# A change to a kernel

A Trainium2 kernel in raw Bass. Each change is traced through the code before it is run; then its result is given, and at the end why.

## The inputs

From the reference program:

~~~python
D_MODEL = 1024
BATCH = 1
SEQ = 512
DEPTH = 2
N_EVEN = (DEPTH + 1) // 2
N_ODD = DEPTH // 2
D_PLE = 256
D_FF = 4 * D_MODEL
DN_ALPHA = (2.0 * DEPTH) ** 0.25
DN_BETA = (8.0 * DEPTH) ** -0.25
LN_EPS = 1e-5
NEG = -1e30
A_HEADS = 4
A_DH = D_MODEL // 8
A_W = A_HEADS * A_DH
A_CONV = 4
A_CHUNK = 64
B_HEADS = 8
B_DH = 64
B_W = B_HEADS * B_DH
B_KV = 2
B_HPG = B_HEADS // B_KV
B_KVW = B_KV * B_DH
B_CMP_LEN = 32
B_CMP_STRIDE = 16
B_CMP_HID = 128
B_SEL_BLK = 64
B_SEL_N = 16
B_WIN = 512
B_QBLK = 64
C_HEADS = 8
C_DN = 128
C_DR = 64
C_DV = 128
C_QL = 512
C_KVL = 256
C_IDX_HEADS = 8
C_IDX_DH = 64
C_IDX_DR = 32
C_TOPK = 256
C_QBLK = 128
ROPE_BASE = 10000.0
EVEN_SIZES = (A_W, A_W, A_W, A_W, A_HEADS, A_HEADS, B_W, B_KVW, B_KVW, B_KVW, B_KVW, B_KVW, B_KVW, 3 * B_HEADS)
ODD_SIZES = (C_QL, C_KVL, C_DR, C_IDX_DH, C_IDX_HEADS)
D_MIX = D_MODEL
CHUNK = 128
A_GROUPS = 4
A_WIDTH = D_MIX // 4
A_HEAD = A_WIDTH // A_GROUPS
B_GROUPS = 4
B_WIDTH = D_MIX // 4
CONV_W = 3
def setup_inputs(seed=0):
    out = dict(first_inputs(seed))
    for name, value in second_inputs(seed + 1).items():
        if name != "x":
            out[name + "_2"] = value
    return out
def setup_inputs(seed=0):
    import zlib
    import numpy as np
    out = dict(_drawn_inputs(seed))
    spreads = {}
    factors = {'e_a_i_b': 8.0,
     'e_a_norm': 8.0,
     'e_b_cmp_pos': 8.0,
     'e_b_cmp_w1': 5.015,
     'e_b_cmp_w2': 2.897,
     'e_b_g_b': 8.0,
     'o_q_norm': 8.0,
     'o_kv_norm': 8.0,
     'o_ik_g': 8.0,
     'o_ik_b': 8.0}
    for name, (base, spread) in spreads.items():
        noise = np.random.default_rng([zlib.crc32(name.encode()), seed]).standard_normal(out[name].shape)
        drawn = base * np.exp(spread * noise) if base else spread * noise
        out[name] = __import__('jax').numpy.asarray(drawn.astype(out[name].dtype))
    for name, factor in factors.items():
        out[name] = (out[name] * factor).astype(out[name].dtype)
    return out
~~~

## The kernel

This version passes the check below. Parts that the changes do not touch are left out, as marked.

~~~python
from contextlib import ExitStack
import numpy as np
import concourse.bass as bass
from concourse import mybir
F = mybir.dt.float32
R = mybir.dt.float32r
B = mybir.dt.bfloat16
I32 = mybir.dt.int32
ACT = mybir.ActivationFunctionType
ALU = mybir.AluOpType
AX = mybir.AxisListType.X
T, D, DFF, DFF2 = 512, 1024, 4096, 2816
NT = T // 128
# ... lines 14 to 26 left out
FINAL = 13
# ... lines 28 to 31 left out
    def at(self, *name):
        if self.known is None:
            return None
        sem, value = self.known[name]
        return sem, self.sems[sem], value
# ... lines 37 to 40 left out
    def inc(self, *names):
        self.n += self.step
        for name in names:
            self.values.counted[name] = (self.name, self.n)
        return self.sem, self.step
# ... lines 46 to 53 left out
    def wait_ge(self, event):
        if event is None:
            return
        name, sem, value = event
        if value > self.passed.get(name, 0):
            self.eng.wait_ge(sem, value)
            self.passed[name] = value
class Ring:
    def __init__(self, nc):
        self.bank = [nc.alloc_psum_tensor(f"bank{i}", [128, 512], F) for i in range(8)]
        self.place, self.tenant, self.queue = {}, [None] * 8, list(range(8))
    def take(self, key, keep=False):
        b = self.queue.pop(0)
        before, self.tenant[b], self.place[key] = self.tenant[b], key, b
        if not keep:
            self.queue.append(b)
        return before
    def drop(self, key):
        self.queue.append(self.place[key])
    def of(self, key):
        return self.bank[self.place[key]]
class Slots:
    def __init__(self, plan, split):
        self.plan, self.split, self.i, self.ahead = plan, split, 0, 0
# ... lines 78 to 81 left out
    def get(self, tag, later=0):
        assert self.plan[self.i + later].tag == tag, (self.plan[self.i + later].tag, tag)
        self.prepare()
        return self.i + later
    def done(self, n=1):
        self.i += n
# ... lines 88 to 94 left out
class Handover:
    def __init__(self, stats, mean, scale, turn, turned):
        self.stats, self.mean, self.scale, self.turn_, self.turned_ = stats, mean, scale, turn, turned
        self.kind, self.round, self.half, self.pending, self.moved = None, 0, set(), set(), set()
    def next(self, kind):
        self.kind, self.round = kind, self.round + 1
    def updated(self, tt, c):
        if c == 512 and tt:
            self.finish(tt - 1)
        if c == 512 and tt == NT - 1:
            for first in (0, 1):
                if first in self.moved:
                    self.turned(first)
        self.stats(tt, c)
        if c != 512:
            return
        if self.kind == "none":
            self.pending.add(tt)
            return
        self.mean(tt)
        self.half.add(tt)
        if self.kind == "ln" or tt == NT - 1:
            self.finish(tt)
    def finish(self, tt):
        if tt in self.half:
            self.half.remove(tt)
            if self.kind == "rms" and tt - 2 in self.pending:
                self.turned(tt - 2)
            self.scale(tt)
            self.pending.add(tt)
    def turn(self, tt):
        self.finish(tt)
        if tt in self.pending and self.kind != "final":
            self.pending.remove(tt)
            self.turn_(tt)
            self.moved.add(tt)
    def turned(self, tt):
        self.turn(tt)
        if tt in self.moved:
            self.moved.remove(tt)
            self.turned_(tt)
# ... lines 136 to 148 left out
class Unit:
    def __init__(self, key, f0, n):
        self.key, self.f0, self.n = key, f0, n
        self.loads, self.items = {}, {}
    def quarter(self, f, tt):
# ... lines 154 to 156 left out
        self.n, self.view, self.halves, self.before, self.after = n, view, halves, before, after
        self.unit, self.name, self.items = None, None, []
class Item:
    def __init__(self, tag, load, halves, before, k0, kn, low, unit=None, p=None):
        self.tag, self.load, self.halves, self.before, self.k0, self.low, self.unit, self.p = tag, load, halves, before, k0, low, unit, p
        self.cols = (kn - k0, load.view.shape[2])
class Plan:
    def __init__(self):
        self.loads, self.items, self.raw_at, self.split_at, self.pair, self.half = [], [], {}, {}, 0, 0
        self.wide, self.after, self.share = False, None, 0
# ... lines 167 to 175 left out
        before = [self.raw_at[x] for x in halves if x in self.raw_at]
# ... lines 177 to 180 left out
    def item(self, tag, load, n, k0, kn, low, unit=None, p=None):
        if n == 2:
            self.half += self.half % 2
        halves = [(self.half + i) % 4 for i in range(n)]
        self.half = (self.half + n) % 4
        before = sorted({self.split_at[x] for x in halves if x in self.split_at})
# ... lines 187 to 191 left out
        pair, nk = self.pairs(1)[0], view.shape[1]
        load = self.load(view, [2 * pair, 2 * pair + 1])
        share, self.share = share or self.share > 0, max(0, self.share - 1)
# ... lines 195 to 198 left out
    def halves(self, tag, view):
# ... lines 200 to 203 left out
    def units(self, tag, keys, start=False):
        units, loaded = [], set()
        for key, view, f0, n in keys:
            u = Unit(key, f0, n)
            pair = self.pairs(2)
            c = f0 * 128
            for name, k, h, half in (("11", 0, 0, 2 * pair[0]), ("21", 4, 0, 2 * pair[1]), ("12", 0, 1, 2 * pair[0] + 1),
                                     ("22", 4, 1, 2 * pair[1] + 1)):
                u.loads[name] = (view[:, k:k + 4, c + 128 * n * h:c + 128 * n * (h + 1)], [half])
            units.append(u)
        for i, p in product_order(len(units)):
            u = units[i]
            if i not in loaded:
                loaded.add(i)
                for name in ("11", "21", "12", "22"):
                    u.loads[name] = self.load(*u.loads[name])
                    self.loads[u.loads[name]].name, self.loads[u.loads[name]].unit = name, u
            host = {1: "11", 2: "21", 3: "22", 4: "21", 5: "11", 6: "11", 7: "12"}[p]
            low = "pool" if p in ON_POOL and not (start and (i == 0 or p == 2)) else "dve"
            u.items[p] = self.item(tag, u.loads[host], 1, 0, 4, low, u, p)
        return units
def weight_plan(I):
    plan, blocks = Plan(), {}
# ... lines 227 to 233 left out
        nk = v.shape[1]
# ... lines 235 to 256 left out
        parts = chunks(DFF // 128)
        plan.wide, plan.after = True, ("even", "odd")[i]
# ... lines 259 to 266 left out
        plan.wide = i == 1
    def plan_glu(g, u, d, l, which):
        vg, vu, vd = kview(g, l), kview(u, l), kview(d, l)
        parts = gated_chunks(DFF2 // 128)
        plan.wide = True
# ... lines 272 to 280 left out
        plan.wide = (l, which) == (0, 2)
# ... lines 282 to 288 left out
    add_fm("o_uv", kview("o_w_uv"), 0, 1024, 512)
    add_tm("o_out", kview("o_w_out", 0), 0, D, True)
    plan_mlp(1)
    for l in range(2):
        plan_glu("ffn1_w_gate_2", "ffn1_w_up_2", "ffn1_w_down_2", l, 1)
# ... lines 294 to 299 stand in the diff
        plan_glu("ffn2_w_gate_2", "ffn2_w_up_2", "ffn2_w_down_2", l, 2)
    return plan, blocks
class Kit:
    pass
def memory(nc, k):
# ... lines 305 to 307 left out
    k.idb, k.mv, k.rs = sb("idb", [128, 128], B), sb("mv", [128, 16, 2]), sb("rs", [128, 16])
# ... lines 309 to 314 left out
    k.con, k.st = sb("con", [128, C_N]), sb("st", [128, 16, 2, 6])
# ... lines 316 to 319 left out
    k.gb = sb("gb", [128, 2, D])
# ... lines 321 to 428 left out
    k.made = Signal(nc, v, "s_made")
# ... lines 430 to 442 left out
    at = h % 2 * HALF + EDGE
# ... lines 444 to 453 left out
def quarter(x, unit, c, base):
# ... lines 455 to 457 left out
def tensor_program(nc, k):
    pe, M, at, made, ring, con = Engine(nc.tensor), nc.tensor, k.at, k.made, k.ring, k.con
    xh, xl, ident, idb, cmb = k.xh, k.xl, k.ident, k.idb, k.cmb
    x = (xh, xl)
    slots = Slots(k.plan.items, lambda j: None)
    def take(key, keep=False):
        before = ring.take(key, keep)
        if before is not None:
            pe.wait_ge(at("free", before))
        return ring.of(key)
    def mm3(o, lh, ll, rh, rl, start, stop, more=False):
        M.matmul(o, lh, rh, start=start, stop=False, skip_group_check=more)
        M.matmul(o, lh, rl, start=False, stop=False, skip_group_check=more)
        return M.matmul(o, ll, rh, start=False, stop=stop, skip_group_check=more)
    def weights(j):
        pe.wait_ge(at("lo", j))
        if k.plan.items[j].low == "both":
            pe.wait_ge(at("lov", j))
# ... lines 476 to 485 stand in the diff
            i.then_inc(*made.inc(("made", (*key, f))))
    def turned(tt):
        pe.wait_ge(at("xl", ho.round, tt))
    ho = Handover(lambda tt, c: None, lambda tt: None, lambda tt: None, turn, turned)
    def fm_product(j, m, bank, key, src, cols, nk, need, last):
        per = k.plan.items[j].cols[0]
        for kk in range(nk):
            if kk % per == 0:
                wh, wl = weights(j + kk // per)
            if need:
                pe.wait_ge(at(*need(kk)))
# ... lines 497 to 503 left out
    def fm(tag, keys, src, nk=8, need=None):
# ... lines 505 to 529 left out
    def units(tag, blocks, first):
        for i, p in product_order(len(blocks)):
            u = blocks[i]
            j = slots.get(tag)
            wh, wl = weights(j)
            if first and p in (3, 5, 6, 7):
                pe.wait_ge(at("operand", ho.round, p))
            if p in (6, 7, 3):
                pe.wait_ge(at("snap", u.key, {6: 1, 7: 6, 3: 5}[p]))
            elif p == 4:
                pe.wait_ge(at("sum", u.key, "22"))
            key = ("bank", u.key, {5: "b", 3: "b", 2: "c"}.get(p, "a"))
            bank = take(key, p != 2) if p in (1, 5, 2) else ring.of(key)
            hi, lo = k.wide.x[p]
            for m in range(u.n):
                for kk in range(4):
                    ins = mm3(bank[:, m * 256:m * 256 + 256], wh[:, kk, m * 128:m * 128 + 128], wl[:, kk, m * 128:m * 128 + 128],
                              hi[:, kk, :], lo[:, kk, :], p in (1, 5, 2) and m + kk == 0, (m, kk) == (u.n - 1, 3), True)
            ins.then_inc(*made.inc(("product", u.key, p), ("used", j)))
            if p in (3, 4):
                ring.drop(key)
# ... lines 551 to 556 stand in the diff
            ho.turned(tt)
        s = slice(tt * 128, tt * 128 + 128)
        for kk in range(*kr):
            if need:
                pe.wait_ge(at(*need(kk, tt)))
            i = mm3(bank[:, 0:n], src[0][:, kk, s], src[1][:, kk, s], wh[:, kk - kr[0], :], wl[:, kk - kr[0], :],
                    kk == 0, kk == nk - 1)
        names = [("made", key)] if kr[1] == nk else []
        if last:
            names.append(("used", j))
        if names:
            i.then_inc(*made.inc(*names))
    def tm(tag, name, c0, c1, src, nk=8, need=None, early=False, turns=True, after=None, turn_after=1, pairs=False, during=None):
        for c in range(c0, c1, 512):
            n = min(512, c1 - c)
            key = [(*name, c, tt) for tt in range(NT)]
            if pairs and c == c0:
                parts = k_items(nk)
                for tts in ((0, 1), (2, 3)):
                    for p, kr in enumerate(parts):
                        j = slots.get(tag, 0 if tts[0] else p)
                        for tt in tts:
                            if p == 0:
                                take(key[tt], True)
                            tm_part(j, kr, ring.of(key[tt]), key[tt], tt, src, nk, need, n, turns, tt == NT - 1)
                            if kr[1] == nk:
                                ring.drop(key[tt])
                        if tts[0]:
                            slots.done()
                        elif p < 2:
                            ho.turn(2 + p)
# ... lines 588 to 594 stand in the diff
                            if p == 0:
                                take(key[tt], True)
                            tm_part(j, kr, ring.of(key[tt]), key[tt], tt, src, nk, need, n, last=tt == 3)
                            if kr[1] == nk:
                                ring.drop(key[tt])
                                if after:
                                    after(tt, c)
                        if tts[-1] == 3:
                            slots.done()
                            if p == turn_after:
                                ho.finish(1)
# ... lines 606 to 611 stand in the diff
                for tt in range(NT):
                    if kr[0] == 0:
                        take(key[tt], True)
                    tm_part(j, kr, ring.of(key[tt]), key[tt], tt, src, nk, need, n, turns, tt == NT - 1)
                    if kr[1] == nk:
                        ring.drop(key[tt])
                        if after:
                            after(tt, c)
                    elif during:
                        during(kr[0], tt)
# ... lines 622 to 624 left out
    def fm_units(tag, keys, src, nk=8):
# ... lines 626 to 632 left out
    def tm_units(tag, name, n, src, nk=8, need=None):
        j = slots.get(tag)
        wh, wl = weights(j)
        for tt in range(NT):
# ... lines 637 to 639 left out
            for kk in range(nk):
                if need:
                    pe.wait_ge(at(*need(kk)))
                i = mm3(bank[:, 0:n], src[0][:, kk, s], src[1][:, kk, s], wh[:, kk, 0:n], wl[:, kk, 0:n], kk == 0, kk == nk - 1)
            i.then_inc(*made.inc(("made", key), *([("used", j)] if tt == NT - 1 else [])))
# ... lines 645 to 650 left out
    def even():
        e = k.even
        j, keys = slots.get("e_in"), [("e_in", 0), ("e_in", 1)]
        for key in keys:
            take(key, True)
        for kk in range(8):
            if kk % 4 == 0:
                wh, wl = weights(j + kk // 4)
            pe.wait_ge(at("x", kk))
            for m, key in enumerate(keys):
                c = slice(m * 128, m * 128 + 128)
                i = mm3(ring.of(key)[:, :], wh[:, kk % 4, c], wl[:, kk % 4, c], xh[:, kk, :], xl[:, kk, :], kk == 0, kk == 7)
                if kk == 7:
                    i.then_inc(*made.inc(("made", key), *([("used", j + 1)] if m else [])))
            if kk == 3:
                i.then_inc(*made.inc(("used", j)))
        for key in keys:
# ... lines 668 to 671 left out
        wh, wl = weights(j)
        bank = take(("e_g",))
        for kk in range(8):
            i = mm3(bank[0:96, :], wh[:, kk, :], wl[:, kk, :], xh[:, kk, :], xl[:, kk, :], kk == 0, kk == 7)
        i.then_inc(*made.inc(("made", ("e_g",)), ("used", j)))
# ... lines 677 to 681 left out
        bank = take(("gts",))
        for tt in range(NT):
# ... lines 684 to 704 left out
        bank = take(("gcol",))
        for n, src in enumerate((e.r_g, e.r_em)):
# ... lines 707 to 713 left out
        bank = take(("kc",))
# ... lines 715 to 780 left out
        units = memory()
        next(units)
        bank = take(("vc",))
# ... lines 784 to 793 left out
        def first(n):
# ... lines 795 to 857 left out
    def mlp(i):
        s = k.wide
        parts = chunks(DFF // 128)
        for q, (a, b) in enumerate(parts):
            blocks = k.blocks["up", i, a]
# ... lines 863 to 866 left out
            tm("down", ("down", i, q), 0, D, (s.uh, s.ul), nk=b - a, need=lambda kk, tt: low(blocks, a + kk, tt), early=last,
               after=residual if last else None, turn_after=2)
# ... lines 869 to 875 left out
        def after(tt, c):
            if c == 0 and tt == 0:
                ho.next("none" if i == 0 else "rms")
            ho.updated(tt, c)
        tm("gate", ("gate", i), 0, D, x, early=True, after=after, turn_after=2)
        made.so_far(("end", f"mlp{i}", "pe"))
    def glu(l, which):
        s = k.wide
        parts = gated_chunks(DFF2 // 128)
        g = 2 * l + which
        for q, (a, b) in enumerate(parts):
            blocks = k.blocks["glu", g, a]
# ... lines 888 to 893 left out
            tm("down", ("gdown", g, q), 0, D, (s.uh, s.ul), nk=b - a, need=lambda kk, tt: low(blocks, a + kk, tt), early=last,
               after=residual if last else None)
            made.so_far(("u used", "glu", g, q))
        made.so_far(("end", f"glu{g}", "pe"))
    def odd():
# ... lines 899 to 925 left out
        def work():
# ... lines 927 to 938 left out
            wh, wl = weights(j)
# ... lines 940 to 949 left out
            for c in (0, 512):
                j = slots.get("o_uv")
                wh, wl = weights(j)
# ... lines 953 to 962 left out
        units = work()
        for tt, _ in enumerate(tm_units("o_tm", ("iq",), 512, x, 4, lambda kk: ("cq turned", kk))):
            if tt > 2:
                turn_index_query(tt - 3)
        for tt, _ in enumerate(tm_units("o_tm", ("q",), 512, x, 4)):
# ... lines 968 to 992 left out
        def first(n):
# ... lines 994 to 1039 left out
    def mixer(l):
# ... lines 1041 to 1070 left out
        def scores(hh):
            for t in range(NT):
                n = T - t * 128
                bank = take(("rs", l, hh, t))
                M.matmul(bank[:, 0:n], s.qk[:, 4 + hh, t * 128:(t + 1) * 128], s.qk[:, hh, t * 128:T],
                         start=True, stop=True).then_inc(*made.inc(("made", ("rs", l, hh, t))))
# ... lines 1077 to 1087 left out
        units = fm_units("l_fm", [[("lg", l, 4), ("lg", l, 5)]], x)
# ... lines 1089 to 1102 left out
        def turn_feature(f, src, event):
            pe.wait_ge(event)
# ... lines 1105 to 1123 left out
def scalar_program(nc, k):
    act, A, at, done, ring = Engine(nc.scalar), nc.scalar, k.at, k.act, k.ring
    xh, xl, par, eps, rs, mv = k.xh, k.xl, k.par, k.eps, k.rs, k.mv
    def split(j):
# ... lines 1128 to 1130 left out
        for before in item.before:
            act.wait_ge(at("used", before))
        A.activation(hi, raw, ACT.Copy).then_inc(*k.w_hi.inc(("hi", j)))
    slots = Slots(k.plan.items, split)
    ended = []
    def stats(tt, c):
        if c == 0 and tt == NT - 1:
            A.activation(rs[:, 15:16], eps[:, 0:1], ACT.Sqrt)
    def mean(tt):
        act.wait_ge(at("var", ho.round, tt))
        n = 0 if ho.kind == "ln" else 1
        A.activation(rs[:, tt:tt + 1], mv[:, tt, 1:2], ACT.Sqrt, bias=eps[:, n:n + 1]).then_inc(*done.inc(("root", ho.round, tt)))
    def turn(tt):
        turn_tile(("turn", ho.round, tt), tt, 8)
    def turn_tile(key, tt, nf):
        for f in range(0, nf, 4):
            act.wait_ge(at("made", (*key, f)))
            A.activation(xh[:, f:f + 4, tt * 128:(tt + 1) * 128], ring.of((*key, f))[:, :].rearrange("p (f t) -> p f t", f=4),
                         ACT.Copy).then_inc(*done.inc(("xh", key, f)))
    def keep(tt):
        if ho.round not in WIDE:
            return
        enter()
        for n in range(2):
            key = ("turn", ho.round, tt, 4 * n)
            act.wait_ge(at("xl", ho.round, tt, 4 * n))
            A.activation(k.wide.x32[2 * (tt // 2) + n][:, :, tt % 2 * 128:tt % 2 * 128 + 128],
                         ring.of(key)[:, :].rearrange("p (f t) -> p f t", f=4), ACT.Copy).then_inc(*done.inc(("free", key), ("x32", ho.round, tt)))
    def operand(p):
# ... lines 1160 to 1166 stand in the diff
            ho.turn(0)
            ho.turn(1)
            for p in range(2):
                for n, these in enumerate(two):
                    parts = slots.parts(8)
# ... lines 1172 to 1193 left out
    def tm(tag, name, c0, c1, then, nk=8, early=False, turns=True, between=None, turn_after=1, pairs=False, during=None):
# ... lines 1195 to 1242 left out
    def units(tag, blocks, product, finish, rest=iter(()), first=False):
        waiting = []
        for i, p in product_order(len(blocks)):
            ahead = first and (i, p) in ((0, 6), (1, 1), (1, 5), (1, 6))
            if ahead:
                product(blocks[i], p)
            slots.get(tag)
            slots.done()
            if not ahead:
                product(blocks[i], p)
            if p != 1:
                next(rest, None)
            while waiting and not (first and (i, p) == (0, 4) and len(blocks) > 1):
                finish(*waiting.pop(0))
            if p in (2, 7, 3, 4):
                waiting.append((blocks[i], {2: "11", 7: "22", 3: "12", 4: "21"}[p]))
        while waiting:
            finish(*waiting.pop(0))
    def snap(u, p, dst, *free):
        act.wait_ge(at("product", u.key, p))
        for event in free:
            act.wait_ge(event)
        src = ring.of(("bank", u.key, "b" if p == 5 else "a"))[:, 0:256 * u.n]
        A.activation(dst[:, 0:256 * u.n], src, ACT.Copy).then_inc(*done.inc(("snap", u.key, p)))
# ... lines 1267 to 1270 left out
        for tt in range(NT):
# ... lines 1272 to 1291 left out
    def split_out(key, dst, name, scale=None):
# ... lines 1293 to 1297 left out
    def barrier(stage):
        done.so_far(("end", stage, "act"))
        ended.append(stage)
    def enter():
        while ended:
            stage = ended.pop(0)
# ... lines 1304 to 1308 left out
    def even():
# ... lines 1310 to 1315 left out
        slots.ahead = 2
# ... lines 1317 to 1337 left out
        bank = ring.of(("e_g",))
# ... lines 1339 to 1346 left out
        A.activation(e.r_ls, e.r_ls, ACT.Exp, scale=-1.0).then_inc(*done.inc(("r_ls exp",)))
# ... lines 1348 to 1359 left out
        A.activation(e.r_em, e.r_b, ACT.Exp, scale=-1.0).then_inc(*done.inc(("r_em",)))
# ... lines 1361 to 1418 left out
        units = memory()
# ... lines 1420 to 1422 left out
        def first(n):
# ... lines 1424 to 1482 left out
    def mlp(i):
        s = k.wide
        parts = chunks(DFF // 128)
        rotary = tables() if i == 0 else iter(())
        order = [u for a, _ in parts for u in k.blocks["up", i, a]]
        for q, (a, b) in enumerate(parts):
            def product(u, p):
# ... lines 1490 to 1502 left out
            def finish(u, c):
# ... lines 1504 to 1520 left out
            def plain_rest():
                operand(3)
                yield
                act.wait_ge(at("operand", ho.round, 6))
                for f in range(4):
                    act.wait_ge(at("plain u", i, f))
                    A.activation(s.uh[:, f, :], s.t[1][PLAIN[f]], ACT.Copy).then_inc(*done.inc(("uh", "up", i, f)))
                    yield
# ... lines 1529 to 1558 left out
    def glu(l, which):
        s, g = k.wide, 2 * l + which
        parts = gated_chunks(DFF2 // 128)
        order = [u for a, _ in parts for u in k.blocks["glu", g, a]]
        for q, (a, b) in enumerate(parts):
            def product(u, p):
# ... lines 1565 to 1567 left out
                used = [at("ul" if n % 2 else "gated u", free.key, c)] if free else []
                if n == 1 and c == "12":
                    used = [at("ul", "g_gate", g, 0)]
# ... lines 1571 to 1579 left out
            def finish(u, c):
# ... lines 1581 to 1594 left out
            def plain_rest():
                operand(3)
                yield
                for f in range(2):
                    act.wait_ge(at("gated u", g, f))
                    A.activation(s.uh[:, f, :], s.t[1][PLAIN_GATED[f]], ACT.Copy).then_inc(*done.inc(("uh", "g_gate", g, f)))
                    yield
# ... lines 1602 to 1607 left out
            def final(key, c, tt):
# ... lines 1609 to 1612 left out
    def odd():
# ... lines 1614 to 1619 left out
        for tt in range(NT):
# ... lines 1621 to 1627 left out
        scale = 192 ** -0.5
# ... lines 1629 to 1678 left out
        units = work()
        run(tm_units("o_tm", ("iq",), index_query))
        for tt, _ in enumerate(tm_units("o_tm", ("q",), query, prepare=False)):
# ... lines 1682 to 1725 left out
        def first(n):
# ... lines 1727 to 1756 left out
        barrier("odd")
# ... lines 1758 to 1762 left out
    def mixer(l):
# ... lines 1764 to 1775 left out
        A.activation(rs[:, 0:16], rs[:, 0:16], ACT.Sqrt).then_inc(*done.inc(("uv root", l)))
# ... lines 1777 to 1801 left out
        units = fm_units("l_fm", [[("lg", l, 4), ("lg", l, 5)]], lambda key: None, prepare=False)
# ... lines 1803 to 1813 left out
        for f in range(2):
            act.wait_ge(at("end", f"mixer{l}", "pe"))
            act.wait_ge(at("lconv", l, f))
            A.activation(xh[:, 6 + f, :], s.yb[:, f, :], ACT.Copy).then_inc(*done.inc(("y hi", l, 6 + f)))
        barrier(f"mixer{l}")
# ... lines 1819 to 1828 left out
def vector_program(nc, k):
    dve, V, at, done, ring = Engine(nc.vector), nc.vector, k.at, k.dve, k.ring
    xh, xl, par, con, h, gb = k.xh, k.xl, k.par, k.con, k.h, k.gb
    st, mv, rs, eps = k.st, k.mv, k.rs, k.eps
# ... lines 1833 to 1854 left out
        if p != 5:
            dve.wait_ge(at("sum of", u.items[{6: 5, 7: 5, 4: 6}[p]]))
        x, y = (b, a) if p == 4 else (a, b)
        V.tensor_tensor(b, x, y, ALU.subtract).then_inc(*done.inc(("sum of", j)))
    slots = Slots(k.plan.items, split)
# ... lines 1860 to 1866 stand in the diff
            done.so_far(("scaled", ho.round, tt))
    def mean(tt):
        x, m, var = h[:, tt, :], mv[:, tt, 0:1], mv[:, tt, 1:2]
        dve.wait_ge(at("stats", ho.round, tt, 512))
        if ho.kind == "ln":
            V.bn_aggr(mv[:, tt, :], st[:, tt, :, :]).then_inc(*done.inc(("var", ho.round, tt)))
            dve.wait_ge(done.now())
# ... lines 1874 to 1900 stand in the diff
            zused[tt % 2] = ("turn", ho.round, tt, 4)
    def turn_tile(key, tt, nf, name):
        kept = key[0] == "turn" and key[1] in WIDE
        for f in range(0, nf, 4):
            hi, lo = [x[:, f:f + 4, tt * 128:(tt + 1) * 128] for x in (xh, xl)]
            dve.wait_ge(at("xh", key, f))
            V.tensor_tensor(lo, ring.of((*key, f))[:, :].rearrange("p (f t) -> p f t", f=4), hi.bitcast(F),
                            ALU.subtract).then_inc(*done.inc((*name, f) if kept else ("free", (*key, f)), name))
    def operands():
# ... lines 1910 to 1912 left out
        for tt in range(NT):
            dve.wait_ge(at("x32", r, tt))
        V.tensor_tensor(w.s1, c, d, ALU.add).then_inc(*done.inc(("sum of x", r, 5)))
# ... lines 1916 to 1928 left out
    ho = Handover(stats, mean, scale, turn, lambda tt: None)
# ... lines 1930 to 1957 left out
    def tm(tag, name, c0, c1, then, nk=8, early=False, turns=True, between=None, turn_after=1, pairs=False):
# ... lines 1959 to 2007 left out
    def units(tag, blocks, product, finish, rest=iter(()), ahead=()):
        waiting = []
        for i, p in product_order(len(blocks)):
            now = (p, i) in ahead
            if now:
                product(blocks[i], p)
            slots.get(tag)
            slots.done()
            if p != 1:
                next(rest, None)
            if not now:
                product(blocks[i], p)
            while waiting:
                finish(*waiting.pop(0))
            if p in (2, 7, 3, 4):
                waiting.append((blocks[i], {2: "11", 7: "22", 3: "12", 4: "21"}[p]))
        for _ in rest:
            pass
        while waiting:
            finish(*waiting.pop(0))
    def add_bank(u, p, t):
        key = ("bank", u.key, {2: "c", 7: "a", 3: "b"}[p])
        dve.wait_ge(at("product", u.key, p))
        dve.wait_ge(at("snap", u.key, {2: 1, 7: 5, 3: 6}[p]))
        V.tensor_tensor(t, t, ring.of(key)[:, 0:256 * u.n], ALU.add).then_inc(*done.inc(
            ("sum", u.key, SUM[p]), *([("free", key)] if p != 7 else [])))
    def low_u(s, u, c, a, t):
        dve.wait_ge(at("uh", u.key, c))
        V.tensor_tensor(quarter(s.ul, u, c, a), t.rearrange("p (f t) -> p f t", t=256), quarter(s.uh, u, c, a).bitcast(F),
                        ALU.subtract).then_inc(*done.inc(("ul", u.key, c)))
# ... lines 2038 to 2043 stand in the diff
                V.scalar_tensor_tensor(x, x, scale_h, y, ALU.mult, ALU.add).then_inc(*done.inc(*names))
            else:
                V.scalar_tensor_tensor(x, y, scale_y, x, ALU.mult, ALU.add).then_inc(*done.inc(*names))
            if final:
                if stage and c == 512 and tt == NT - 1:
                    barrier(stage)
                ho.updated(tt, c)
# ... lines 2051 to 2053 left out
        for tt in range(NT):
# ... lines 2055 to 2073 left out
    def split_out(key, hi_event, hi, lo, name, scale=None):
# ... lines 2075 to 2083 left out
    def barrier(stage):
        done.so_far(("end", stage, "dve"))
        ended.append(stage)
    def enter():
        while ended:
            stage = ended.pop(0)
            for other in ("pe", "act", "pool"):
                dve.wait_ge(at("end", stage, other))
    def rope(x, o, c, s, t, heads, half, *names):
# ... lines 2093 to 2102 left out
        V.tensor_tensor(o2, t[:, 0], t[:, 1], ALU.add).then_inc(*done.inc(*names))
# ... lines 2104 to 2106 left out
    def even():
# ... lines 2108 to 2113 left out
        slots.ahead = 2
# ... lines 2115 to 2286 left out
        units = memory()
        next(units)
        dve.wait_ge(at("an"))
        key, src = ("vc",), ring.of(("vc",))[0:31, 0:128].rearrange("p (g d) -> p g d", d=64)
# ... lines 2291 to 2296 left out
        def first(n):
# ... lines 2298 to 2304 left out
        def scaled(n):
# ... lines 2306 to 2313 left out
            for hf in range(2):
                p = e.p_of[br][hf][:, 0:nk]
                V.tensor_scalar(p, p, c[:, hf:hf + 1], gate[:, hf:hf + 1], ALU.mult, ALU.mult).then_inc(*done.inc(("P scaled", n)))
        def second(n):
# ... lines 2318 to 2321 left out
            for z in range(0, nk, 256):
                key = ("at", n, z)
                w, cols = min(128, nk - z), -(-min(256, nk - z) // 128) * 256
                if n >= 3:
                    dve.wait_ge(at("PT used", n - 3))
# ... lines 2327 to 2357 left out
        barrier("even")
# ... lines 2359 to 2362 left out
    def tables():
# ... lines 2364 to 2372 left out
        for n in range(2):
# ... lines 2374 to 2377 left out
            V.tensor_scalar(ang[:, 1], ang[:, 0], 1.0 / (2 * np.pi), 0.25 if n == 0 else 0.0, ALU.mult, ALU.add).then_inc(*done.inc())
            dve.wait_ge(done.now())
            V.tensor_scalar(ang[:, 1], ang[:, 1], big, None, ALU.add).then_inc(*done.inc())
# ... lines 2381 to 2384 left out
            V.scalar_tensor_tensor(ang[:, 2], ang[:, 1], -c1, ang[:, 0], ALU.mult, ALU.add).then_inc(*done.inc())
            dve.wait_ge(done.now())
            V.scalar_tensor_tensor(ang[:, 2], ang[:, 1], -c2, ang[:, 2], ALU.mult, ALU.add).then_inc(*done.inc())
            dve.wait_ge(done.now())
            V.scalar_tensor_tensor(ang[:, 2], ang[:, 1], -c3, ang[:, 2], ALU.mult, ALU.add).then_inc(*done.inc(("left", n)))
# ... lines 2390 to 2396 left out
    def mlp(i):
        s = k.wide
        parts = chunks(DFF // 128)
        rotary = tables() if i == 0 else iter(())
        order = [u for a, _ in parts for u in k.blocks["up", i, a]]
        for q, (a, b) in enumerate(parts):
            def tile(u, c):
                return s.t[order.index(u) % 2][c][:, 0:256 * u.n]
            def product(u, p):
                if p in SUM:
                    add_bank(u, p, tile(u, SUM[p]))
            def finish(u, c):
# ... lines 2409 to 2411 left out
            def plain_rest():
                low_operand(3, s.x32[1])
                for _ in range(3):
                    yield
                for f in range(4):
                    dve.wait_ge(at("uh", "up", i, f))
                    V.tensor_tensor(s.ul[:, f, :], s.t[1][PLAIN[f]], s.uh[:, f, :].bitcast(F), ALU.subtract).then_inc(*done.inc(("ul", "up", i, f)))
                    if f:
                        yield
            def low_p():
                dve.wait_ge(at("ph", i))
# ... lines 2423 to 2429 stand in the diff
            if q == 1:
                ho.next("ln")
        for c in (0, 512):
            tm("ple", ("ple", i), c, c + 512, lambda key, c, tt: None, nk=2, turns=False)
            ho.turn(2 + c // 512)
        def gate(key, c, tt):
            if c == 0 and tt == 0:
                ho.next("none" if i == 0 else "rms")
# ... lines 2438 to 2441 left out
            V.tensor_tensor(x, x, g, ALU.add).then_inc(*done.inc(("gate used", i, c, tt), ("h", ho.round, tt, c)))
            if c and tt == NT - 1:
                barrier(f"mlp{i}")
# ... lines 2445 to 2449 left out
    def glu(l, which):
        s, g = k.wide, 2 * l + which
        parts = gated_chunks(DFF2 // 128)
        order = [u for a, _ in parts for u in k.blocks["glu", g, a]]
        for q, (a, b) in enumerate(parts):
            def product(u, p):
# ... lines 2456 to 2464 left out
                elif p == 4 and n % 2:
                    key = ("bank", u.key, "a")
                    dve.wait_ge(at("product", u.key, 4))
# ... lines 2468 to 2471 left out
            def finish(u, c):
# ... lines 2473 to 2481 left out
            def plain_rest():
                low_operand(3, s.x32[1])
                for _ in range(4):
                    yield
                for f in range(2):
                    dve.wait_ge(at("uh", "g_gate", g, f))
                    V.tensor_tensor(s.ul[:, f, :], s.t[1][PLAIN_GATED[f]], s.uh[:, f, :].bitcast(F), ALU.subtract).then_inc(*done.inc(("ul", "g_gate", g, f)))
# ... lines 2489 to 2495 stand in the diff
            tm("down", ("gdown", g, q), 0, D, residual(None, 0.5, last, f"glu{g}"), nk=b - a, early=last)
    def odd():
        o = k.odd
        z, wkk, kk, rl, isc = o.z, o.wkk, o.kk, o.rl, o.isc
        def o_in(key, c, tt):
            if c == 0:
# ... lines 2502 to 2506 left out
                V.bn_stats(st[:, tt, 0, :], z[:, tt, 0:512]).then_inc(*done.inc(("z stats", tt)))
        def root(tt, slot):
            i = slot * 4 + tt
            m, var = mv[:, i, 0:1], mv[:, i, 1:2]
            V.bn_aggr(mv[:, i, :], st[:, i, 0:1, :]).then_inc(*done.inc())
            dve.wait_ge(done.now())
            V.scalar_tensor_tensor(var, m, m, var, ALU.mult, ALU.add).then_inc(*done.inc(("o var", slot, tt)))
        def scale_rows(tt, lo, hi, slot, *names):
# ... lines 2515 to 2517 left out
            V.reciprocal(r, r).then_inc(*done.inc())
# ... lines 2519 to 2521 left out
        for tt in range(NT):
            dve.wait_ge(at("z stats", tt))
            root(tt, 0)
        for tt in range(NT):
# ... lines 2526 to 2529 left out
        for tt in range(NT):
            dve.wait_ge(at("z", 512, tt))
            V.bn_stats(st[:, 8 + tt, 0, :], z[:, tt, 832:896]).then_inc(*done.inc())
            dve.wait_ge(done.now())
            V.bn_aggr(mv[:, 8 + tt, :], st[:, 8 + tt, 0:1, :]).then_inc(*done.inc(("ik var",)))
# ... lines 2535 to 2537 left out
        V.reciprocal(r, r).then_inc(*done.inc())
        dve.wait_ge(done.now())
        for tt in range(NT):
            ik = z[:, tt, 832:896]
            V.tensor_scalar(ik, ik, mv[:, 8 + tt, 0:1], rs[:, 8 + tt:9 + tt], ALU.subtract, ALU.mult).then_inc(*done.inc())
# ... lines 2543 to 2546 left out
        V.tensor_tensor(ik, ik, bcast(par[:, P_IKB:P_IKB + 64], NT, 64), ALU.add).then_inc(*done.inc(("ik",)))
# ... lines 2548 to 2584 left out
        units = work()
        run(tm_units("o_tm", ("iq",), index_query, prepare=False))
        for tt in range(NT):
            V.bn_stats(st[:, 4 + tt, 0, :], z[:, tt, 512:768]).then_inc(*done.inc())
# ... lines 2589 to 2591 left out
        for tt in range(NT):
            scale_rows(tt, 512, 768, 1, ("ckv",))
        dve.wait_ge(at("made", ("kr", "turned")))
        def index_scores(q):
            n, acc = (q + 1) * 128, isc[q]
            for hh in range(8):
# ... lines 2598 to 2601 left out
                else:
                    dve.wait_ge(at("iw", q, hh - 1))
                    V.scalar_tensor_tensor(acc, r, w, acc, ALU.mult, ALU.add).then_inc(*done.inc(("iw", q, hh)))
# ... lines 2605 to 2640 left out
        def first(n):
# ... lines 2642 to 2712 left out
        for tt in range(NT):
# ... lines 2714 to 2792 left out
        units = fm_units("l_fm", [[("lg", l, 4), ("lg", l, 5)]], use_gate)
# ... lines 2794 to 2826 left out
def gpsimd_program(nc, k):
    pool, G, at, done, I = Engine(nc.gpsimd), nc.gpsimd, k.at, k.pool, k.I
    gb, cs = k.gb, k.cs
# ... lines 2830 to 2837 left out
    slots = Slots(k.plan.items, split)
# ... lines 2839 to 2849 left out
    def barrier(stage):
        done.so_far(("end", stage, "pool"))
        ended.append(stage)
    def enter():
        while ended:
            stage = ended.pop(0)
# ... lines 2856 to 2872 left out
        slots.ahead = 2
# ... lines 2874 to 2878 left out
        for tt in range(NT):
# ... lines 2880 to 2896 left out
    def mlp(i):
        s = k.wide
        for q, (a, b) in enumerate(chunks(DFF // 128)):
            if i == 0 and q == 1:
                G.dma_start(s.posi[:, :], I["positions"]).then_inc(*k.landed["pos"].inc(("pos",)))
            blocks = k.blocks["up", i, a]
# ... lines 2903 to 2917 left out
    def glu(l, which):
        g = 2 * l + which
        after = I["mix_norm_2"][l:l + 1, :]
        if which == 2:
            after = I["ffn1_norm_2"][1:2, :] if l == 0 else I["final_norm_2"]
# ... lines 2923 to 2927 left out
        barrier(f"glu{g}")
    def odd():
# ... lines 2930 to 2932 left out
        G.memset(o.krT[:, :, :], 0.0).then_inc(*done.inc(("kr empty",)))
# ... lines 2934 to 2936 left out
        G.tensor_copy(o.kk[:, :, 0, 64:128], o.kk[:, :, 0, 0:64]).then_inc(*done.inc(("kr",)))
# ... lines 2938 to 2946 left out
        def index_scores(q):
            acc = o.isc[q]
            for hh in range(1, 8):
                pool.wait_ge(at("weighted i", q, hh))
                pool.wait_ge(at("iw", q, hh - 1))
                G.tensor_tensor(acc, acc, o.rl[:, hh % 2, :], ALU.add).then_inc(*done.inc(("iw", q, hh)))
            diag = acc[:, q * 128:q * 128 + 128]
            pool.wait_ge(at("iw", q, 7))
            G.tensor_tensor(diag, diag, k.con[:, C_CM:C_CM + 128], ALU.add).then_inc(*done.inc(("isc", q)))
# ... lines 2956 to 2966 left out
        barrier("odd")
# ... lines 2968 to 2971 left out
    def mixer(l):
# ... lines 2973 to 2982 left out
        barrier(f"mixer{l}")
# ... lines 2984 to 2993 left out
def sync_program(nc, k):
    sp, S, at, I = Engine(nc.sync), nc.sync, k.at, k.I
    def load(n):
        x = k.plan.loads[n]
        kt, c = x.view.shape[1:]
        if x.after:
            for engine in ("pe", "act", "dve", "pool"):
                sp.wait_ge(at("end", x.after, engine))
        for before in x.before:
# ... lines 3003 to 3012 left out
        S.dma_start(raw_view(k, x).rearrange("p (k c) -> p k c", c=c), x.view).then_inc(*k.landed["w", x.halves[0]].inc(("raw", n)))
# ... lines 3014 to 3021 left out
    for n in range(2):
        for half in range(2):
            S.dma_start(k.even.cmp[n][half],
                        I["e_b_cmp_w1"][n][:, half * 1024:half * 1024 + 1024]).then_inc(*k.landed["cmp"].inc(("cmp", n)))
    for j in range(3, len(k.plan.loads)):
        load(j)
# ... lines 3028 to 3034 stand in the diff
def build(nc, I, out, known):
    values, k = Values(known), Kit()
    k.I, k.out, k.at, k.landed = I, out, values.at, {}
    k.plan, k.blocks = weight_plan(I)
    k.ring = Ring(nc)
# ... lines 3040 to 3088 left out
    at = np.cumsum([0, 512, 512, 512, 512, 4, 4, 512, 128, 128, 128, 128, 128, 128, 24])
# ... lines 3090 to 3125 left out
~~~

## The check

Each version is built for the chip and then run in the instruction-level simulator with its race detector on. The run must end, and the outputs must be finite and agree with the reference within bounds. A version can fail by a data race, a semaphore race, a deadlock, NaN or inf, wrong values, a read of memory that it has not written, or a refusal by the build. The simulator fills memory that was never written with NaN and refuses most reads of bytes that still belong to an earlier tile.

## Change 1, to the kernel above

~~~diff
--- before.py
+++ after.py
@@ -294,6 +294,7 @@
         v = kview("w_in_2", l)
         add_fm("l_fm", v, 768, 1280, fine=4)
         add_tm("l_gm", v, 0, 512)
+        plan.share = 4
         add_tm("l_ret", v, 1280, 3328)
         add_fm("l_fm", v, 512, 768)
         add_tm("l_out", kview("w_out_2", l), 0, D, True)
@@ -476,10 +477,14 @@
         return slot_views(k, j)
     def turn(tt):
         src = {"rms": k.zt[:, tt % 2, :], "o": k.odd.o[:, tt % 2, :]}.get(ho.kind, k.h[:, tt, :])
-        pe.wait_ge(at("scaled", ho.round, tt))
-        turn_tile(src, ("turn", ho.round, tt), 8)
-    def turn_tile(src, key, nf):
+        halves = (ho.round, tt) if ho.kind in ("ln", "rms") and tt > 1 else None
+        if not halves:
+            pe.wait_ge(at("scaled", ho.round, tt))
+        turn_tile(src, ("turn", ho.round, tt), 8, halves)
+    def turn_tile(src, key, nf, halves=None):
         for f in range(0, nf, 4):
+            if halves:
+                pe.wait_ge(at("scaled" if f else "scaled half", *halves))
             bank = take((*key, f))
             for j in range(4):
                 i = M.transpose(bank[:, j * 128:(j + 1) * 128], src[:, (f + j) * 128:(f + j + 1) * 128], ident)
@@ -551,6 +556,27 @@
             slots.done()
     def k_items(nk):
         return [(k, min(k + 2, b)) for a, b in k_parts(nk) for k in range(a, b, 2)]
+    def last_tile(tag, key, c, src, nk, need):
+        bank = take(key, True)
+        parts = k_items(nk)
+        s = slice((NT - 1) * 128, NT * 128)
+        for a in range(2):
+            w = slice(a * 256, a * 256 + 256)
+            for p, kr in enumerate(parts):
+                j = slots.get(tag, 0 if a else p)
+                wh, wl = weights(j)
+                for kk in range(*kr):
+                    pe.wait_ge(at(*need(kk, NT - 1)))
+                    i = mm3(bank[:, w], src[0][:, kk, s], src[1][:, kk, s], wh[:, kk - kr[0], w], wl[:, kk - kr[0], w],
+                            a + kk == 0, kk == nk - 1, True)
+                names = [("made", key if a else (*key, "first"))] if kr[1] == nk else []
+                if a:
+                    names.append(("used", j))
+                if names:
+                    i.then_inc(*made.inc(*names))
+                if a:
+                    slots.done()
+        ring.drop(key)
     def tm_part(j, kr, bank, key, tt, src, nk, need, n, turns=True, last=False):
         wh, wl = weights(j)
         if turns:
@@ -588,7 +614,7 @@
                 continue
             if early and c + 512 >= c1:
                 parts = k_items(nk)
-                for tts in ((0, 1), (2,), (3,)) if ho.kind == "final" else ((0, 1), (2, 3)):
+                for tts in ((0, 1), (2,)) if ho.kind == "final" else ((0, 1), (2, 3)):
                     for p, kr in enumerate(parts):
                         j = slots.get(tag, 0 if tts[-1] == 3 else p)
                         for tt in tts:
@@ -606,6 +632,9 @@
                                 ho.turn(0)
                             if p == min(turn_after + 1, len(parts) - 2):
                                 ho.turn(1)
+                if ho.kind == "final":
+                    last_tile(tag, key[3], c, src, nk, need)
+                    after(3, c)
                 continue
             for kr in k_items(nk):
                 j = slots.get(tag)
@@ -1160,7 +1189,13 @@
         w, r = k.wide, ho.round
         act.wait_ge(at("sum of x", r, p))
         A.activation(w.x[p][0], {5: w.s1, 6: w.s2, 7: w.x32[2], 3: w.x32[1]}[p], ACT.Copy).then_inc(*done.inc(("operand hi", r, p)))
-    ho = Handover(stats, mean, lambda tt: None, turn, keep)
+    def scale(tt):
+        if ho.kind == "final" and tt == NT - 1:
+            x = k.h[:, tt, 0:512]
+            act.wait_ge(at("first half", tt))
+            act.wait_ge(at("inverse", ho.round, tt))
+            A.activation(x, x, ACT.Copy, scale=rs[:, tt:tt + 1]).then_inc(*done.inc(("scaled half", ho.round, tt)))
+    ho = Handover(stats, mean, scale, turn, keep)
     def fm(tag, keys, then):
         if ho.pending or ho.moved or ho.half:
             two, keys = keys[:2], keys[2:]
@@ -1860,7 +1895,15 @@
     ended = []
     zused = [None, None]
     def stats(tt, c):
-        if ho.kind != "none":
+        if ho.kind == "final" and tt == NT - 1:
+            if c == 0:
+                dve.wait_ge(at("h", ho.round, tt, 0))
+                for a in range(2):
+                    V.bn_stats(st[:, 4, a, :], h[:, tt, a * 256:a * 256 + 256]).then_inc(*done.inc(("stats", ho.round, tt, 0)))
+                dve.wait_ge(at("gains", ho.round))
+                dve.wait_ge(at("stats", ho.round, tt, 0))
+                V.tensor_tensor(h[:, tt, 0:512], h[:, tt, 0:512], gb[:, 0, 0:512], ALU.mult).then_inc(*done.inc(("first half", tt)))
+        elif ho.kind != "none":
             dve.wait_ge(at("h", ho.round, tt, c))
             V.bn_stats(st[:, tt, c // 512, :], h[:, tt, c:c + 512]).then_inc(*done.inc(("stats", ho.round, tt, c)))
         elif c == 512:
@@ -1874,27 +1917,31 @@
             dve.wait_ge(at("gains", ho.round))
             V.scalar_tensor_tensor(x, x, m, gb[:, 0, :], ALU.subtract, ALU.mult).then_inc(*done.inc(("centred", ho.round, tt)))
         else:
-            V.bn_aggr(mv[:, tt, :], st[:, tt, :, :]).then_inc(*done.inc())
+            pieces = st[:, tt, :, :]
+            if ho.kind == "final" and tt == NT - 1:
+                pieces = st[:, 4:6, :, :].rearrange("p a b c -> p (a b) c")
+            V.bn_aggr(mv[:, tt, :], pieces).then_inc(*done.inc())
             dve.wait_ge(done.now())
             V.scalar_tensor_tensor(var, m, m, var, ALU.mult, ALU.add).then_inc(*done.inc(("var", ho.round, tt)))
     def scale(tt):
         x, r = h[:, tt, :], rs[:, tt:tt + 1]
         dve.wait_ge(at("root", ho.round, tt))
-        V.reciprocal(r, r).then_inc(*done.inc())
+        V.reciprocal(r, r).then_inc(*done.inc(("inverse", ho.round, tt)))
         dve.wait_ge(done.now())
+        parts = [(slice(0, D), "scaled")] if tt < 2 else [(slice(0, 512), "scaled half"), (slice(512, D), "scaled")]
         if ho.kind == "ln":
             dve.wait_ge(at("centred", ho.round, tt))
-            V.scalar_tensor_tensor(x, x, r, gb[:, 1, :], ALU.mult, ALU.add).then_inc(*done.inc(("scaled", ho.round, tt)))
+            for c, name in parts:
+                V.scalar_tensor_tensor(x[:, c], x[:, c], r, gb[:, 1, c], ALU.mult, ALU.add).then_inc(*done.inc((name, ho.round, tt)))
         else:
             dve.wait_ge(at("gains", ho.round))
             z = x if ho.kind == "final" else k.zt[:, tt % 2, :]
             if ho.kind != "final" and zused[tt % 2]:
                 dve.wait_ge(at("made", zused[tt % 2]))
-            if ho.kind == "final" and tt == NT - 1:
-                V.scalar_tensor_tensor(z[:, 0:512], x[:, 0:512], r, gb[:, 0, 0:512], ALU.mult, ALU.mult).then_inc(*done.inc(("scaled half", tt)))
-                V.scalar_tensor_tensor(z[:, 512:D], x[:, 512:D], r, gb[:, 0, 512:D], ALU.mult, ALU.mult).then_inc(*done.inc(("scaled", ho.round, tt)))
-                return
-            V.scalar_tensor_tensor(z, x, r, gb[:, 0, :], ALU.mult, ALU.mult).then_inc(*done.inc(("scaled", ho.round, tt)))
+            if ho.kind == "final":
+                parts = [(slice(512 if tt == NT - 1 else 0, D), "scaled")]
+            for c, name in parts:
+                V.scalar_tensor_tensor(z[:, c], x[:, c], r, gb[:, 0, c], ALU.mult, ALU.mult).then_inc(*done.inc((name, ho.round, tt)))
     def turn(tt):
         turn_tile(("turn", ho.round, tt), tt, 8, ("xl", ho.round, tt))
         if ho.kind == "rms":
@@ -2038,6 +2085,16 @@
     def residual(scale_h, scale_y, final, stage=None):
         def then(key, c, tt):
             x, y = h[:, tt, c:c + 512], ring.of(key)[:, :]
+            if final and ho.kind == "final" and (c, tt) == (512, NT - 1):
+                for a in range(2):
+                    w = slice(a * 256, a * 256 + 256)
+                    dve.wait_ge(at("made", key) if a else at("made", (*key, "first")))
+                    V.scalar_tensor_tensor(x[:, w], y[:, w], scale_y, x[:, w], ALU.mult, ALU.add).then_inc(*done.inc(("h quarter", a)))
+                    dve.wait_ge(at("h quarter", a))
+                    V.bn_stats(st[:, 5, a, :], x[:, w]).then_inc(*done.inc(("stats", ho.round, tt, c)))
+                barrier(stage)
+                ho.updated(tt, c)
+                return
             dve.wait_ge(at("made", key))
             names = [("free", key)] + ([("h", ho.round, tt, c)] if final else [])
             if scale_h is not None:
@@ -2423,7 +2480,7 @@
                 V.tensor_tensor(s.pl, s.pr, s.ph.bitcast(F), ALU.subtract).then_inc(*done.inc(("pl", i)))
             if q == 0:
                 fm("up", [[("up", i, 0), ("up", i, 1)], [("up", i, 2), ("up", i, 3)]], lambda key: None)
-            units("up", k.blocks["up", i, a], product, finish, iter(()) if q else plain_rest(), () if q else ((7, 0),))
+            units("up", k.blocks["up", i, a], product, finish, iter(()) if q else plain_rest(), () if q else ((2, 0), (7, 0)))
             last = q == len(parts) - 1
             tm("down", ("down", i, q), 0, D, residual(ALPHA if q == 0 else None, 1.0, last), nk=b - a, early=last,
                between=low_p if last else None, turn_after=2)
@@ -2489,7 +2546,7 @@
                     yield
             if q == 0:
                 fm("glu", [[(part, g, 0), (part, g, 1)] for part in ("g_gate", "g_up")], plain)
-            units("glu", k.blocks["glu", g, a], product, finish, iter(()) if q else plain_rest(), ((7, 2), (2, 3)) if q else ((7, 0), (7, 1)))
+            units("glu", k.blocks["glu", g, a], product, finish, iter(()) if q else plain_rest(), ((7, 2), (2, 3)) if q else ((2, 0), (7, 0), (7, 1)))
             if q == 1:
                 ho.next("final" if (l, which) == (1, 2) else "rms")
             last = q == len(parts) - 1
@@ -3028,7 +3085,7 @@
     for tt in range(NT - 1):
         sp.wait_ge(at("scaled", FINAL, tt))
         S.dma_start(k.out[tt * 128:(tt + 1) * 128, :], k.h[:, tt, :]).then_inc(*k.landed["out"].inc(("out",)))
-    for c, event in ((0, at("scaled half", NT - 1)), (512, at("scaled", FINAL, NT - 1))):
+    for c, event in ((0, at("scaled half", FINAL, NT - 1)), (512, at("scaled", FINAL, NT - 1))):
         sp.wait_ge(event)
         S.dma_start(k.out[(NT - 1) * 128:NT * 128, c:c + 512], k.h[:, NT - 1, c:c + 512]).then_inc(*k.landed["out"].inc(("out",)))
     sp.wait_ge(at("out"))
~~~

### Trace

1. Hunks in order.
- `weight_plan`: `plan.share = 4` before `l_ret`.
- PE `turn`/`turn_tile`: for ln and rms with tt 2 and 3, the f=0 wait becomes "scaled half" and the f=4 wait "scaled".
- New `last_tile`: one ring bank, columns 0:256 then 256:512, events `(*key,"first")`, key and ("used", j).
- PE `tm`: the final kind loses group (3,) and calls `last_tile` and `after(3, c)`.
- ACT gains `scale` on `k.h[:, 3, 0:512]`.
- DVE `stats`: pieces st[:,4,0:2] and the gain multiply "first half". `mean`: four pieces from st[:,4:6]. `scale`: split writes and "inverse".
- `residual`: last tile in two quarters, st[:,5,0:2].
- `units` ahead lists gain (2, 0).
- Sync: a renamed event.

2. `plan.share = 4`. `share, self.share = share or self.share > 0, max(0, self.share-1)` marks four calls and returns to 0. PE's `weights` waits "lo", and "lov" when `low == "both"`. The split code for the sharers is left out, so nothing printed faults this.

3. Half turns. DVE for tt=2 has parts (0:512, "scaled half") and (512:D, "scaled"); tt=0 has one part, "scaled". PE sets halves only for `ho.kind in ("ln","rms") and tt > 1`, the same tiles. Is a name waited on that nobody raises? Final never turns (`self.kind != "final"`), and "none" and "o" keep the old wait. For f=0 the transposes read columns 0:512, the bytes of the first part. For f=4 they read 512:1024, under "scaled". While PE reads half 0, DVE writes half 1: disjoint SBUF bytes. zt reuse still waits on `zused`, the f=4 event of the earlier tile, which PE raises after f=0. Sound.

4. `last_tile`, slot arithmetic. With n parts: a=0 reads `get(tag, p)` for p=0..n-1 with no done. a=1 reads `get(tag, 0)` then `done()`, so it walks the same n items and raises ("used", j) on each. Groups (0,1) and (2,) still index p without done, since tts[-1] is 1 and 2. The count matches the old (3,) group. The skipped `ho.finish`/`ho.turn` calls issue nothing on PE in the final round, as its scale is an empty lambda and turn is barred.

5. `last_tile`, accumulation bits. At a=0, kk=0 start is True and clears the bank's bits. At a=1, kk=0 start is `a + kk == 0`, False; columns 256:512 have clear bits, so the first write overwrites. The Trainium skill's PSUM page allows a later group without `first_mm` on disjoint columns. The values come out right if nobody else interferes.

6. Who else touches that bank? PE raises `("made", (*key,"first"))` on the last matmul of a=0 and proceeds straight to a=1. Its only waits there are `weights(j)` and `need(kk, 3)`, all satisfied already in a=0. DVE runs `dve.wait_ge(... at("made", (*key, "first")))` and then `scalar_tensor_tensor(x[:, w], y[:, w], ...)` with y = `ring.of(key)`, columns 0:256 of the same bank on 128 partitions. Meanwhile PE issues 3 matmuls per kk of 256 columns into columns 256:512 of that bank. Does anything order them? "h quarter" 0 is waited on only by DVE; PE waits on no DVE event that follows this read inside `last_tile`. So TensorE writes and VectorE reads one bank in all four quadrants with nothing between them. The skill's PSUM page says this raises PSUM_COLLISION even at disjoint columns, with colliding readers mostly getting wrong data; it says to guard by bank × quadrant. The disjoint columns prevent only a byte overlap.

7. Is the overlap likely in time? DVE is idle on "first" once its earlier tiles are done, and the second half has 3·nk matmuls. With nk around ten that is some thirty matmuls at roughly 100 ns, against one DVE read of 256 elements. Overlap follows unless DVE is well behind. Elsewhere in printed code such sharing is gated: `units` makes PE wait "snap" before p 6, 7 and 3, and "sum" before p 4. This place has no such wait.

8. DVE stats. At (3,0) it writes st[:,4,0] and st[:,4,1] under one name; the later count wins, so the wait before the in-place multiply covers both reads. The quarters fill st[:,5,0:2] with "stats" 512, which `mean` awaits. All four pieces are 256 long, 4×6 fields, and (a b) merges contiguously inside st [128,16,2,6]. All are written first. "gains" is awaited earlier than before; its pool lines are left out.

9. ACT `scale`. It waits "first half" and "inverse", both DVE's, then reads and writes h[:,3,0:512] with rs[:,3:4]. DVE handles only 512:D for tt=3. Sync waits ("scaled half", FINAL, 3), which ACT raises. The [P,1] scale is a legal pointer operand.

10. The residual branch drops ("free", key) and ("h", round, 3, 512). No later `take` is printed after the final tile, and `stats` for final tt=3, c=512 no longer waits on "h". ACT's `final` body is left out; a use of the name there cannot be ruled on.

11. (2, 0) ahead. DVE does `add_bank` for p=2 before `slots.get` and before `next(rest)`. PE at p=2 waits on no "operand" (only 3, 5, 6, 7), and rest's first step supplies operand 3. Item j's low part could be needed first, but (7, 0) already relies on lookahead of one item; the body of `prepare` is left out. No cycle appears in the printed lines.

12. Weighing: the one found fault is step 6, met at the last tile of the final down projection. Everything before it appears ordered. The doubt is whether the check tracks conflict by bank or only by bytes; by bytes the values would come out right. The forecast is a PSUM bank conflict between PE's second half and DVE's read of the first.

Verdict before the run: it fails with a data race (chance of passing: 38 in 100).

### Result

The version failed with a data race.

~~~text
PsumBankConflict: PSUM bank conflict (core 0): DVE READ(bank1) and the earlier PE WRITE(bank1) both use PSUM bank 1, partitions 0-31, and nothing orders them: the earlier instruction is PE instruction #19637 and engine DVE is only synchronized with PE instructions through #19617.
Prior Instruction I-21342 :  PE Matmult out=[dt.float32@bank1_set+256:[[512, 128], [1, 256]]] in=[dt.float32r@wlo0_set+1288:[[2064, 128], [1, 256]], dt.float32r@uh_w_set+3456:[[4096, 128], [1, 128]]] start_tensor_calc=False stop_tensor_calc=False tile_size=(128, 128) tile_position=(0, 0) 
Current Instruction I-31355 : DVE TensorScalarPtr wait:S[s_made]>=1561 out=[dt.float32@h_set+3584:[[4096, 128], [1, 256]]] in=[dt.float32@bank1_set:[[512, 128], [1, 256]], 0.5, dt.float32@h_set+3584:[[4096, 128], [1, 256]]] op0=AluOpType.mult reverse0=False op1=AluOpType.add reverse1=False apply_transpose=False is_tensor_scalar_addr=False is_scalar_tensor_tensor=True is_tensor_tensor_scan=False negate_second_output=False  update:S[s_dve_out]++1
~~~

## Trying a fix

Step 6 found it: PE #19637 writes bank1 from column 256 (`bank1_set+256`) while DVE's quarter-0 read of `bank1_set`, behind `s_made` 1561, is ordered only after #19617. Each half needs its own bank; a PE wait would hold back the second half that the change overlaps.

~~~diff
--- before.py
+++ after.py
@@ -558,9 +558,9 @@
         return [(k, min(k + 2, b)) for a, b in k_parts(nk) for k in range(a, b, 2)]
     def last_tile(tag, key, c, src, nk, need):
-        bank = take(key, True)
         parts = k_items(nk)
         s = slice((NT - 1) * 128, NT * 128)
         for a in range(2):
             w = slice(a * 256, a * 256 + 256)
+            bank = take(key if a else (*key, "first"))
             for p, kr in enumerate(parts):
                 j = slots.get(tag, 0 if a else p)
@@ -569,5 +569,5 @@
                     pe.wait_ge(at(*need(kk, NT - 1)))
                     i = mm3(bank[:, w], src[0][:, kk, s], src[1][:, kk, s], wh[:, kk - kr[0], w], wl[:, kk - kr[0], w],
-                            a + kk == 0, kk == nk - 1, True)
+                            kk == 0, kk == nk - 1, True)
                 names = [("made", key if a else (*key, "first"))] if kr[1] == nk else []
                 if a:
@@ -577,5 +577,4 @@
                 if a:
                     slots.done()
-        ring.drop(key)
     def tm_part(j, kr, bank, key, tt, src, nk, need, n, turns=True, last=False):
         wh, wl = weights(j)
@@ -2089,5 +2088,7 @@
                 for a in range(2):
                     w = slice(a * 256, a * 256 + 256)
-                    dve.wait_ge(at("made", key) if a else at("made", (*key, "first")))
+                    part = key if a else (*key, "first")
+                    y = ring.of(part)[:, :]
+                    dve.wait_ge(at("made", part))
                     V.scalar_tensor_tensor(x[:, w], y[:, w], scale_y, x[:, w], ALU.mult, ALU.add).then_inc(*done.inc(("h quarter", a)))
                     dve.wait_ge(at("h quarter", a))
~~~

The halves now lie in different banks, and each group starts with its own cleared bits. The extra `take` should recycle the bank of the c=0, tt=0 tile, whose "free" event DVE raises in `residual`, so no cycle appears. No later `take` is printed, so the missing "free" events stay harmless. The remaining risk is a second fault in the final tile's scaling by ACT and DVE or in left-out lines, which looks small. Chance of passing: 86 in 100.

The patched version passed the check.

The run confirms that separate banks for the two halves clear the conflict and that no second fault shows in the simulator; the patched version was not run on a chip. This cures the fault: DVE may still read the first half while PE computes the second. It gives up only the shared bank, taking one PSUM bank more. Which bank the extra `take` recycles was not shown, and no hunk was tested alone.

## Why change 1 failed

Between two engines, order is needed per PSUM bank and quadrant, even for disjoint columns; the message and the Trainium skill's PSUM page both say so. On a chip an overlap raises `PSUM_COLLISION`, and the reader mostly gets wrong data (not run). Before the change, PE signalled the last tile only after its last matmul into the bank, so DVE's read came after every write there.

The trace in hindsight. Step 6 decided it: one bank, an early event, and no PE wait on DVE's read. Step 7's "With nk around ten" is a guess, since `gated_chunks` is left out, and it is too high. The message's `uh_w_set+3456` is 6·512+384, so kk=6 and nk is at least 7; the row of `uh_w_set` is 4096 = 8·512 elements, so nk is at most 8. The second half is then at most 24 matmuls, not some thirty; the forecast does not depend on it. The message's `start_tensor_calc=False` does not test step 5, because the second matmul of `mm3` always has `start=False`. Steps 2, 8, 10 and 11 lean on left-out split, gains, `final` and `prepare` lines. Step 12's doubt, whether the check tracks banks or only bytes, is settled: banks, reported by partition group. The patched version keeps the half turns, the statistics, the ACT `scale` and the (2, 0) entries, so the doubts there did not make the check fail.

To carry over. When a change signals part of a PSUM bank early so that another engine can read it, check that the matmuls that follow go to a different bank, or to other 32-partition quadrants of the same bank, or wait for the reader; disjoint columns within the same bank and quadrant do not separate the engines.
